# A change to a kernel

A Trainium2 kernel in Tile. Each change is traced through the code before it is run; then its result is given, and at the end why.

## The inputs

From the reference program:

~~~python
D_MODEL = 1024
BATCH = 1
SEQ = 512
DEPTH = 1
CHUNK = 64
Q_BLOCK = 128
MIX_WIDTH = D_MODEL
CONV_CH = MIX_WIDTH // 2
CONV_K = 31
N_HEADS = 8
V_HEAD_DIM = (MIX_WIDTH - CONV_CH) // N_HEADS
QK_NOPE_DIM = 64
QK_ROPE_DIM = 32
QK_HEAD_DIM = QK_NOPE_DIM + QK_ROPE_DIM
Q_LORA_RANK = D_MODEL // 4
KV_LORA_RANK = D_MODEL // 8
ROPE_THETA = 10000.0
IN_WIDTH = 2 * CONV_CH + Q_LORA_RANK + KV_LORA_RANK + QK_ROPE_DIM
N_GROUPS = 4
EXPERTS_PER_GROUP = 8
N_EXPERTS = N_GROUPS * EXPERTS_PER_GROUP
TOP_K = 2
D_EXPERT = D_MODEL // 4
EPS = 1e-6
kernel_name = "hybrid_conv_mla_hmoe_block"
_drawn_inputs = setup_inputs
def setup_inputs(seed: int = 0) -> dict:
    key = jax.random.key(seed)
    ks = jax.random.split(key, 32)
    f32 = jnp.float32
    def nrm(k, shape, scale):
        return jax.random.normal(k, shape, f32) * scale
    def gain(k, n):
        return 1.0 + 0.01 * jax.random.normal(k, (DEPTH, n), f32)
    positions = (jax.random.randint(ks[2], (BATCH, 1), 0, 4096, dtype=jnp.int32)
                 + jnp.arange(SEQ, dtype=jnp.int32)[None, :])
    return {
        "x": nrm(ks[0], (BATCH, SEQ, D_MODEL), 1.0),
        "c": nrm(ks[1], (BATCH, D_MODEL), 1.0),
        "positions": positions,
        "w_ada": nrm(ks[3], (DEPTH, D_MODEL, 6 * D_MODEL), 0.5 * D_MODEL ** -0.5),
        "b_ada": nrm(ks[4], (DEPTH, 6 * D_MODEL), 0.01),
        "norm_mix": gain(ks[5], D_MODEL),
        "w_in": nrm(ks[6], (DEPTH, D_MODEL, IN_WIDTH), D_MODEL ** -0.5),
        "conv_w": nrm(ks[7], (DEPTH, CONV_K, CONV_CH), CONV_K ** -0.5),
        "conv_b": nrm(ks[8], (DEPTH, CONV_CH), 0.01),
        "conv_ln_g": gain(ks[9], CONV_CH),
        "conv_ln_b": nrm(ks[10], (DEPTH, CONV_CH), 0.01),
        "q_a_norm": gain(ks[11], Q_LORA_RANK),
        "w_q_b": nrm(ks[12], (DEPTH, Q_LORA_RANK, N_HEADS * QK_HEAD_DIM), Q_LORA_RANK ** -0.5),
        "kv_a_norm": gain(ks[13], KV_LORA_RANK),
        "w_kv_b": nrm(ks[14], (DEPTH, KV_LORA_RANK, N_HEADS * (QK_NOPE_DIM + V_HEAD_DIM)), KV_LORA_RANK ** -0.5),
        "q_norm": gain(ks[15], QK_HEAD_DIM),
        "k_norm": gain(ks[16], QK_HEAD_DIM),
        "w_out": nrm(ks[17], (DEPTH, MIX_WIDTH, D_MODEL), MIX_WIDTH ** -0.5),
        "norm_ffn": gain(ks[18], D_MODEL),
        "w_group": nrm(ks[19], (DEPTH, D_MODEL, N_GROUPS), D_MODEL ** -0.5),
        "b_group": nrm(ks[20], (DEPTH, N_GROUPS), 0.01),
        "w_expert": nrm(ks[21], (DEPTH, D_MODEL, N_EXPERTS), D_MODEL ** -0.5),
        "b_expert": nrm(ks[22], (DEPTH, N_EXPERTS), 0.01),
        "w_gate_e": nrm(ks[23], (DEPTH, N_EXPERTS, D_MODEL, D_EXPERT), D_MODEL ** -0.5),
        "w_up_e": nrm(ks[24], (DEPTH, N_EXPERTS, D_MODEL, D_EXPERT), D_MODEL ** -0.5),
        "w_down_e": nrm(ks[25], (DEPTH, N_EXPERTS, D_EXPERT, D_MODEL), D_EXPERT ** -0.5),
    }
def setup_inputs(seed=0):
    import zlib
    import numpy as np
    out = dict(_drawn_inputs(seed))
    spreads = {}
    factors = {'b_ada': 5.422,
     'norm_mix': 8.0,
     'conv_b': 8.0,
     'conv_ln_g': 8.0,
     'conv_ln_b': 8.0,
     'q_a_norm': 8.0,
     'kv_a_norm': 8.0,
     'q_norm': 8.0,
     'k_norm': 8.0,
     'norm_ffn': 8.0,
     'b_group': 8.0,
     'b_expert': 8.0}
    for name, (base, spread) in spreads.items():
        noise = np.random.default_rng([zlib.crc32(name.encode()), seed]).standard_normal(out[name].shape)
        drawn = base * np.exp(spread * noise) if base else spread * noise
        out[name] = __import__('jax').numpy.asarray(drawn.astype(out[name].dtype))
    for name, factor in factors.items():
        out[name] = (out[name] * factor).astype(out[name].dtype)
    return out
~~~

## The kernel

This version passes the check below. Parts that the changes do not touch are left out, as marked.

~~~python
import math
from contextlib import ExitStack
from itertools import chain, islice
import numpy as np
import concourse.bass as bass
import concourse.tile as tile
from concourse import mybir
from concourse._compat import with_exitstack
from concourse.masks import make_identity
F32 = mybir.dt.float32
F32R = mybir.dt.float32r
BF16 = mybir.dt.bfloat16
I32 = mybir.dt.int32
AF = mybir.ActivationFunctionType
OP = mybir.AluOpType
# ... lines 16 to 27 left out
EARLY = slice(0, 3), slice(24, 27)
NSTAT, NLONG = 6, 9
NSHORT = 32 - NSTAT - NLONG
CONV_POOL, CONV_PE = (1,), 3
@with_exitstack
def hybrid_block(ctx: ExitStack, tc: tile.TileContext, A, out, dbg=None, stop=None):
# ... lines 34 to 41 left out
            tc.cur_priority = self.p
        def __exit__(self, *a):
            tc.cur_priority = self.old
# ... lines 45 to 51 stand in the diff
    FQ = 0, 1
    F2, F3 = (1, 1, 1, 1), (1, 1, 1, 2)
    WARM = (2, 5, 4, 5, 1, 7)
# ... lines 55 to 58 left out
    REP_AT = 1
    nosync = mybir.DependencyInfo(mybir.DependencyClass.NoSync, mybir.DependencyReason.DATA)
    sync = mybir.DependencyInfo(mybir.DependencyClass.Sync, mybir.DependencyReason.DATA)
# ... lines 62 to 68 stand in the diff
    uid = [0]
    def nm(s):
        uid[0] += 1
# ... lines 72 to 74 left out
    def S(shape, dt=F32):
        return slots.tile(shape, dt, tag="s", name=nm("s"))
    def T(shape=(128, 512), dt=F32):
        return tmp.tile(list(shape), dt, tag="t", name=nm("t"))
    def small(w, dt=F32, bufs=4, tag=None):
        return tmp.tile([128, w], dt, tag=tag or f"sm{w}", name=nm("sm"), bufs=bufs)
    def acc(shape=(128, 512), dt=F32):
        return psum.tile(list(shape), dt, tag="acc", name=nm("acc"), bufs=4)
    def fb(shape=(128, 512), dt=F32):
        return psum.tile(list(shape), dt, tag="f", name=nm("f"), bufs=2)
    def tr(shape=(128, 512), dt=F32):
        return psum.tile(list(shape), dt, tag="tr", name=nm("tr"), bufs=2)
    def C(shape, dt=F32, name=None, uname=None):
        return const.tile(list(shape), dt, tag=name, name=uname or name)
    def mm3(o, lh, ll, rh, rl, start, stop):
        pe.matmul(o, lh, rh, start=start, stop=False)
        pe.matmul(o, lh, rl, start=False, stop=False)
        pe.matmul(o, ll, rh, start=False, stop=stop)
    sm = C([128, _NS], name="smalls")
# ... lines 94 to 101 left out
    def load_x():
        ts = []
        for i in range(2):
            xt = S([128, 2, 1024])
            for s in range(2):
                sp.dma_start(xt[:, s, :], xv[:, 2 * i + s, :])
            ts.append(xt)
# ... lines 109 to 113 left out
    def load_ada(q):
        f, n = ADA[q]
        if n == 1:
            both = S([128, 2, 8, 128])
        for v in (1, 0):
            t = both[:, v] if n == 1 else S([128, 8, 256])
            sp.dma_start(t, w_ada[:, :, v * 1024 + f * 128:v * 1024 + (f + n) * 128])
            ada_a[v, q] = t
    for q, (f, n) in enumerate(ADA):
        load_ada(q)
        if f % 2 == 0:
            win.append(W([128, 2, 672]))
# ... lines 126 to 130 left out
    ident = C([128, 128], name="ident")
    make_identity(nc, ident)
    ones = C([128, 128], name="ones")
    dve.memset(ones, 1.0)
    nhalf = C([128, 8], name="nhalf")
    dve.memset(nhalf, -0.5)
    rsx = C([128, 10], name="rsx")
    ssx = rsx[:, 4:8]
    sel = rsx[:, 8:10]
    G1 = C([128, 8], name="G1")
    H1 = C([128, 8], name="H1")
    dve.tensor_tensor(sel, ident[:, 0:65:64], ident[:, 32:97:64], op=OP.add)
    dve.scalar_tensor_tensor(G1, col("b_sca"), 1.0, col("nm"), op0=OP.add, op1=OP.mult)
    pos = C([128, 4], I32, name="pos")
    pool.dma_start(pos, A["positions"].rearrange("o (t p) -> p (o t)", p=128), allow_slow_non_contiguous=True)
    def mean_eps(ssq, n, scale, eps=EPS):
        t = small(n, tag=f"rs{n}")
# ... lines 148 to 153 left out
    cs = C([128, 8], name="cs")
    act.activation(cs, col("c"), AF.Silu)
    def crep(j):
        return cs[:, j:j + 1].to_broadcast([128, 32])
    xh = [C([128, 2, 1024], name="ud"[i], uname=f"xh{i}") for i in range(2)]
    def x_stats(tt):
        xt = xh[tt // 2][:, tt % 2, :]
        act.activation(xt, xrow(tt), AF.Square, accum_out=ssx[:, tt:tt + 1])
# ... lines 162 to 164 left out
    def ada_mm(q, bank=tr):
        n = 128 * ADA[q][1]
        p = bank()
        for r in range(4):
            for g in range(4):
                j = 2 * r + g % 2
                pe.matmul(p[32 * g:32 * g + 32, :n], crep(j), ada_a[1 - g // 2, q][:, j, :],
                          start=(r == 0), stop=(r == 3), tile_position=(0, 32 * g), skip_group_check=True)
        ada_s[q] = T()
        act.copy(ada_s[q][:, :n], p[:, :n])
    def ada_tr(q, bank=tr):
        p2 = bank()
        for i in range(ADA[q][1]):
            pe.matmul(p2[:, 2 * i:2 * i + 2], ada_s[q][:, 128 * i:128 * (i + 1)], sel, start=True, stop=True, skip_group_check=True)
# ... lines 179 to 182 left out
    hTh = [S([128, 4, 512], F32R) for _ in range(2)]
    hTl = [S([128, 4, 512], F32R) for _ in range(2)]
    whl = {}
    def w_chunk(j):
        q, jj = j // 2, j % 2
        if jj == 0:
            whl[q] = (S([128, 2, 672], F32R), S([128, 2, 672], F32R))
        wh, wl = whl[q]
        act.copy(wh[:, jj], win[q][:, jj])
        dve.tensor_tensor(wl[:, jj], win[q][:, jj], wh[:, jj].bitcast(F32), op=OP.subtract)
    def x_tr(j, pt, tts):
        for tt in tts:
            pe.transpose(pt[:, tt * 128:(tt + 1) * 128], xh[tt // 2][:, tt % 2, j * 128:(j + 1) * 128], ident)
    def h_part(j, pt):
        h = T()
        hh, hl = hTh[j // 4][:, j % 4, :], hTl[j // 4][:, j % 4, :]
        act.activation(hh, pt, AF.Identity, scale=G1[:, j:j + 1], bias=H1[:, j:j + 1])
        dve.tensor_scalar(h, pt, G1[:, j:j + 1], H1[:, j:j + 1], op0=OP.mult, op1=OP.add)
        dve.tensor_tensor(hl, h, hh.bitcast(F32), op=OP.subtract)
    def h_chunk(j):
        w_chunk(j)
        pt = tr()
        x_tr(j, pt, range(4))
        h_part(j, pt)
    def sweep1(j):
# ... lines 208 to 210 left out
        for a in range(2):
            cc = slice(a * 128, (a + 1) * 128)
            mm3(pcv[a], wh[:, jj, cc], wl[:, jj, cc], hh, hl, j == 0, j == 7)
            yield
        for tt in range(4):
            cc = slice(tt * 128, (tt + 1) * 128)
            mm3(pcc[tt][:, :416], hh[:, cc], hl[:, cc], wh[:, jj, 256:], wl[:, jj, 256:], j == 0, j == 7)
            yield
    def run(g, n=100):
        for _ in range(n):
            if next(g, 0) == 0:
                break
    cwh = C([128, 124], name="cwh")
    dve.tensor_scalar(cwh, col("cw"), 0.5, None, op0=OP.mult)
    dw = C([128, 4, 512], name="d", uname="dw")
    rp = S([128, 2048])
    u = S([128, 3, 542])
# ... lines 228 to 245 left out
        act.activation(th, pg, AF.Tanh, scale=0.5)
# ... lines 247 to 252 left out
        (ptaps.append(conv_taps_pool(t)) if t in CONV_POOL else taps.append(conv_taps(t)))
    def load_rep():
        rep.append(C([128, 4, 540], name="u", uname="rep"))
# ... lines 256 to 305 left out
    def rope_tables():
# ... lines 307 to 317 left out
        c1 = 6.28125
# ... lines 319 to 346 left out
    in_order.enter_context(tc.manual_schedule(engines={mybir.EngineType.PE, mybir.EngineType.DVE, mybir.EngineType.Activation}))
    pool_order.enter_context(tc.manual_schedule(engines={mybir.EngineType.Pool}))
# ... lines 349 to 359 left out
    for tt in range(3):
# ... lines 361 to 417 left out
    def load_next():
# ... lines 419 to 423 left out
        elif n < 20:
            part, hf = (n - 15) % 2, (n - 16) // 2
# ... lines 426 to 435 left out
    for tt in range(4):
# ... lines 437 to 442 left out
    for tt in range(4):
# ... lines 444 to 518 left out
    def fill(n=1):
# ... lines 520 to 529 left out
    def c_chunk(c):
        pt = tr()
        for tt in range(4):
# ... lines 533 to 535 left out
        act.activation(t, pt, AF.Copy, scale=g)
# ... lines 537 to 567 left out
    def conv_norm():
        p = fb()
        for t in range(4):
            pe.matmul(p[32 * t:32 * t + 32, :], ones[:, :32], dw[:, t, :], start=True, stop=True,
                      tile_position=(0, 32 * t), skip_group_check=True)
# ... lines 573 to 595 left out
        for tt in range(4):
# ... lines 597 to 626 left out
    def qkv_mm(tt, g):
# ... lines 628 to 669 left out
        act.copy(vt[:, tt, :], pvv)
        return qktok
    def qkv_tr(tt, qktok):
        cc = slice(tt * 128, (tt + 1) * 128)
        for name, tok, dst, g in (("q", qktok[:, 0], qT, "qg"), ("k", qktok[:, 1], kT, "kg")):
            for hh in range(2):
                pt = tr()
                for h in range(4):
                    pe.transpose(pt[:96, h * 128:(h + 1) * 128], tok[:, 4 * hh + h, :], ident)
                i = act.activation(dst[hh][:96, :, cc], pt[:96, :].rearrange("p (h n) -> p h n", h=4), AF.Copy,
                                   scale=col(g)[:96, :])
                mask_rows(dst[hh], (name, hh), i)
                yield i
# ... lines 683 to 688 left out
    for tt in range(4):
# ... lines 690 to 696 left out
        for i, _ in enumerate(qkv_tr(tt, tok)):
# ... lines 698 to 703 left out
    def split_wout(part, hf, hi, lo):
        w = wout[part, hf]
        h, l = who[part, hf] = S([128, 4, 512], F32R), S([128, 4, 512], F32R)
        for k in range(5):
# ... lines 708 to 711 left out
            yield
        load_next()
    po = {}
    def wout_part(tt, hf, ks, start=False, stop=False, cols=slice(0, 512), per=1):
        cc = slice(tt % 2 * 128, tt % 2 * 128 + 128)
        b = tt, hf, cols.start % 512
        if start:
            po[b] = acc()
        for i, (part, k) in enumerate(ks):
            h, l = who[part, hf]
# ... lines 722 to 724 left out
            if (i + 1) % per == 0:
                yield
    KA, KB, KC = [(1, k) for k in range(3)], [(0, k) for k in range(4)], [(1, 3)]
    yT[1] = [S([128, 2, 4, 256], F32R) for _ in range(2)]
    rec = C([128, 8, 4], name="rec")
    last_attn = [None]
    heads = {}
    def scores(h, qt):
        hh, hi = h // 4, h % 4
        if qt == 0:
            heads[h] = dict(rs=small(4, tag="rsum"), mx=small(4, tag="mx"), nb=small(4, tag="nb"), e={})
# ... lines 736 to 741 left out
        e = T()
# ... lines 743 to 745 left out
    def p_tr(h, qt):
        H = heads[h]
        if qt == 0:
            H["pT"] = S([128, 4, 512])
        p = tr()
        for kt in range(qt + 1):
            pe.transpose(p[:, kt * 128:(kt + 1) * 128], H["e"][qt][:, kt * 128:(kt + 1) * 128], ident)
        (dve.tensor_copy if qt in PCOPY else act.copy)(H["pT"][:, :qt + 1, qt * 128:(qt + 1) * 128],
# ... lines 754 to 756 left out
    def attn_out(hp):
        pr = tr()
        for qt in range(4):
            for i in range(2):
                pe.matmul(pr[64 * i:64 * i + 64, qt * 128:(qt + 1) * 128], rec[:, 2 * hp + i, qt:qt + 1].to_broadcast([128, 64]), ident,
                          start=True, stop=True, tile_position=(0, 64 * i), skip_group_check=True)
        rb = T()
        act.copy(rb, pr)
        o = acc()
        for kt in range(4):
            for i in range(2):
                h = 2 * hp + i
                last_attn[0] = pe.matmul(o[64 * i:64 * i + 64, kt * 128:], vt[:, kt, 64 * h:64 * h + 64],
                                         heads[h]["pT"][:, kt, kt * 128:], start=(kt == 0), stop=(kt == 3),
                                         tile_position=(0, 64 * i), skip_group_check=True)
        def finish():
            y = T()
# ... lines 774 to 778 left out
    assert [ORDER.count(k) for k in "els"] == [NSTAT // 2, NLONG // 2, NSHORT // 4]
    LAG = 2
    HI, LO, HI1, LO1 = dve.tensor_copy, pool, act.copy, dve
# ... lines 782 to 821 left out
    wd = A["w_down_e"][0].rearrange("e (p c) d -> e p c d", c=2)
    UE, ULONG, NQ = NSTAT // 2, NLONG // 2, NSHORT // 4
# ... lines 824 to 830 stand in the diff
    def load(key, n):
        e, part = key
        o = Wtile()
        o.room = room.pop(0)
        shape = [128, 2, 1024] if part == "d" else [128, 2, 4, 256]
        o.t = (W if o.room == "r" else S)(shape)
        if isinstance(e, int):
            pick = lambda w: w[e]
        else:
            if part == 0:
                reg_of[e] = sp.value_load(od[0:1, e[1]:e[1] + 1], min_val=0, max_val=31)
# ... lines 842 to 860 left out
    for kind in ORDER:
        n_ = sum(k[0] == kind for k in units)
        if kind == "e":
            u_ = n_, [r_.start + n_ for r_ in EARLY], 2
        elif kind == "l":
            u_ = UE + n_, [("p", P0 + 1 + 2 * n_ + i) for i in range(2)], 2
        elif kind == "s":
            u_ = UX + 1 + n_, [("p", Q0 + 1 + 4 * n_ + i) for i in range(4)], 4
        else:
            u_ = UX, [("p", P0), ("p", Q0)], "x"
        ks = [[(e, part) for e in u_[1]] for part in (0, 1, "d")]
        keys += sum(ks if units else [ks[0], ks[2], ks[1]], [])
        units.append((kind, *u_))
# ... lines 874 to 876 left out
    def loads_upto(n):
        while room and nxt[0] < min(n, len(keys)):
            m = LAST.get(keys[nxt[0]], 1)
            if len(room) < m:
                break
            load_keys(keys[nxt[0]:nxt[0] + m])
# ... lines 883 to 889 stand in the diff
            return C([128] + list(shape), dt, name=nm("r"))
# ... lines 891 to 897 stand in the diff
    pool.dma_start(wr[:, :, 0:4], A["w_group"][0].rearrange("(j p) n -> p j n", p=128))
    pool.dma_start(wr[:, :, 8:40], A["w_expert"][0].rearrange("(j p) n -> p j n", p=128))
# ... lines 900 to 902 left out
    gw = C([128, 2, 1024], name="d", uname="gw")
    ga, gf = gw[:, 0], gw[:, 1]
    for i in range(2):
        for hf in range(2):
            sp.dma_start(gw[:, i, 512 * hf:512 * hf + 512], rows[i][2 * i + hf:2 * i + hf + 1, :].to_broadcast([128, 512]))
    run(split_wout(0, 1, HI1, LO1))
    loads_upto(5)
    prb = tr()
    for j in range(8):
        pe.matmul(prb[:, :40], H2n[:, j:j + 1].to_broadcast([128, 128]), wr[:, j, :], start=(j == 0), stop=(j == 7))
    rbias = C([128, 40], name="rbias")
    dve.tensor_tensor(rbias, prb[:, :40], col("rb"), op=OP.add)
    wrg = wr
    dve.tensor_tensor(wrg, wr, G2n[:, :, None].to_broadcast([128, 8, 40]), op=OP.mult)
    def iota(o, pattern, base, cm=0):
        pool.iota(o, pattern=pattern, base=base, channel_multiplier=cm, allow_small_or_imprecise_dtypes=True)
# ... lines 919 to 931 stand in the diff
    dve.tensor_scalar(tokm, tokid, 1000.0, None, op0=OP.subtract)
    kbase, krow, junk, perm, enum = (R([32])[:32] for _ in range(5))
# ... lines 934 to 947 stand in the diff
    onesb = C([128, 128], BF16, name="onesb")
    dve.memset(onesb, 1.0)
    Mall = C([128, 4, 2, 32], BF16, name="Mall")
    val = R([16])
# ... lines 952 to 954 left out
    ridx = C([128, 8], I32, name="ridx")
    ss2 = R([4, 3])
    dve.memset(ss2, 0.0)
    rs2 = R([4])
    scat = []
    roots = []
    PARTS = {tt: [(0, 512), (512, 1024)] if tt < 3 else [(0, 512), (512, 768), (768, 1024)] for tt in range(4)}
    def x2_part(tt, i):
        xr = xrow(tt)
        c0, c1 = PARTS[tt][i]
        hs, ps = slice(c0, c1), slice(c0 % 512, (c1 - 1) % 512 + 1)
        m = T()[:, :c1 - c0]
        dve.tensor_tensor(m, po[tt, c0 // 512, ps.start][:, ps], ga[:, hs], op=OP.mult)
        dve.tensor_tensor(xr[:, hs], xr[:, hs], m, op=OP.add)
        jk = T()[:, :c1 - c0]
        act.activation(jk, xr[:, hs], AF.Square, accum_out=ss2[:, tt, i:i + 1])
        if c1 == 1024:
            st = small(1, tag="st", bufs=2)
            dve.tensor_reduce(st, ss2[:, tt, :], axis=AX.X, op=OP.add)
            roots.append(rstd(rs2[:, tt:tt + 1], st, 1, 1.0 / 1024))
    routed = {}
    plt = []
    def route(tt):
        xr = xrow(tt)
        xc = xr.rearrange("p (q j) -> p j q", j=8)
        if not plt:
            plt.append(fb([128, 4, 40]))
        pl = plt[0][:, tt, :]
        for c0, c1 in PARTS[tt]:
            js = range(c0 // 128, c1 // 128)
            pt = tr()
            for i, j in enumerate(js):
                pe.transpose(pt[:, i * 128:(i + 1) * 128], xr[:, j * 128:(j + 1) * 128], ident)
            xT = T()
            act.copy(xT[:, :c1 - c0], pt[:, :c1 - c0])
            yield
            for i, j in enumerate(js):
                pe.matmul(pl, xT[:, i * 128:(i + 1) * 128], wrg[:, j, :], start=(tt == 0 and j == 0), stop=(j == 7), skip_group_check=True)
            yield
        for hf in range(2):
            xp = T((128, 512))
            act.activation(xp.rearrange("p (j q) -> p j q", j=4), xc[:, 4 * hf:4 * hf + 4, :], AF.Copy, scale=rs2[:, tt:tt + 1])
            act.dma_start(xg[tt * 128:(tt + 1) * 128, 512 * hf:512 * hf + 512], xp)
        L = small(40, tag="L", bufs=4)
        dve.scalar_tensor_tensor(L, pl, rs2[:, tt:tt + 1], rbias, op0=OP.mult, op1=OP.add)
        m8 = small(8, tag="m8", bufs=8)
        i8 = small(8, mybir.dt.uint32, tag="i8", bufs=8)
        dve.max(m8, L[:, :8])
        dve.max_index(i8, m8, L[:, :8])
        pen = small(4, tag="pen", bufs=2)
        dve.tensor_tensor(pen, i4, i8[:, 0:1].to_broadcast([128, 4]), op=OP.not_equal)
        elm = small(32, tag="elm", bufs=2)
        dve.scalar_tensor_tensor(elm.rearrange("p (g e) -> p g e", e=8), pen[:, :, None].to_broadcast([128, 4, 8]), -1e30,
                                 L[:, 8:40].rearrange("p (g e) -> p g e", e=8), op0=OP.mult, op1=OP.add)
        e8 = small(8, tag="m8", bufs=8)
        j8 = small(8, mybir.dt.uint32, tag="i8", bufs=8)
        dve.max(e8, elm)
        dve.max_index(j8, e8, elm)
        M = Mall[:, tt]
        dve.tensor_tensor(M, i32[:, None, :].to_broadcast([128, 2, 32]), j8[:, 0:2, None].to_broadcast([128, 2, 32]), op=OP.is_equal)
        yield
        pk = tr()
# ... lines 1017 to 1019 left out
        if tt == 3:
            cnt.append(tr())
            for t in range(8):
                pe.matmul(cnt[0][:32, :32], onesb[:, :32], Mall[:, t // 2, t % 2, :], start=(t == 0), stop=(t == 7))
        mr = small(2, tag="mr", bufs=2)
        first_two = slice(EARLY[0].start, EARLY[1].start + 1, EARLY[1].start - EARLY[0].start)
        dve.tensor_tensor(mr, M[:, 0, first_two], M[:, 1, first_two], op=OP.add)
        dve.tensor_scalar(mr, mr, rs2[:, tt:tt + 1], None, op0=OP.mult)
        rh = R([2, 32])
        dve.tensor_scalar(rh, M, tokm[:, tt:tt + 1], None, op0=OP.mult)
        oh0[tt] = R([128]) if tt < 2 else small(128, tag="oh0", bufs=2)
        o = oh0[tt].rearrange("p (e q) -> p e q", e=2)
        i64b = i64[:, None, :].to_broadcast([128, 2, 64])
        dve.tensor_tensor(o, i64b, pk[:, first_two, None].to_broadcast([128, 2, 64]), op=OP.is_equal)
        dve.tensor_tensor(o, o, mr[:, :, None].to_broadcast([128, 2, 64]), op=OP.mult)
        rk = small(2, tag="rk", bufs=4)
# ... lines 1036 to 1043 stand in the diff
    def order_keys():
        dve.scalar_tensor_tensor(krow, cnt[0][:32, :32], 32.0, kbase, op0=OP.mult, op1=OP.add)
        dve.scalar_tensor_tensor(junk, krow, 1.0, ident[:32, :32], op0=OP.mult, op1=OP.mult, accum_out=kcol)
        dve.scalar_tensor_tensor(junk, krow, kcol, ones[:32, :32], op0=OP.is_gt, op1=OP.mult, accum_out=place_of)
        dve.tensor_scalar(enum, e32, place_of, ecol, op0=OP.is_equal, op1=OP.mult)
# ... lines 1049 to 1055 stand in the diff
        if not pg:
            pg.extend([acc(), acc()])
        for hf in range(2):
            pe.matmul(pg[hf], oh0[tt], xrow(tt)[:, 512 * hf:512 * hf + 512], start=(tt == 0), stop=(tt == 3), skip_group_check=True)
            yield
    pst = []
    def place(tt, o, r):
        if not pst:
            pst.append(fb())
# ... lines 1065 to 1090 stand in the diff
        for tt in range(4):
            L, m8, e8, j8, M, rh, rk, hot = routed[tt]
            dve.tensor_scalar(ng[:, tt, 0:1], m8[:, 0:1], -1.0, None, op0=OP.mult)
            dve.tensor_scalar(ng[:, tt, 1:2], e8[:, 0:1], -1.0, None, op0=OP.mult)
        for tt in range(4):
            L, m8, e8, j8, M, rh, rk, hot = routed[tt]
            jk3 = small(4, tag="jk3", bufs=2)
            act.activation(jk3, L[:, :4], AF.Exp, bias=ng[:, tt, 0:1], accum_out=gs[:, tt, 0:1])
            act.activation(gs[:, tt, 1:2], e8[:, 1:2], AF.Exp, bias=ng[:, tt, 1:2])
        den = R([4])
        dve.scalar_tensor_tensor(den, gs[:, :, 1], 1.0, gs[:, :, 0], op0=OP.add, op1=OP.mult)
        dve.reciprocal(valv[:, :, 0, 1], den)
        dve.tensor_tensor(valv[:, :, 1, 1], valv[:, :, 0, 1], gs[:, :, 1], op=OP.mult)
        ov = R([4, 2])
# ... lines 1105 to 1129 stand in the diff
                                            in_=valv[:, tt, k, :], in_offset=None, bounds_check=NROW - 1, oob_is_err=False)
                for o in scat:
                    tc.declare_no_dep(d.ins, o.ins, reason="rows of other tokens")
                scat.append(d)
    def steps(main, n, side, m):
# ... lines 1135 to 1140 stand in the diff
        todo.append((n, len(todo), f))
    for tt in range(4):
        step = lambda k=1, tt=tt: run(rs_[tt], k)
        places = lambda tt=tt: (place(tt, 0, routed[tt][5]), tt < 3 and by_expert(tt, 0, routed[tt][5]))
        n = 5 * tt + (5 if tt < 3 else 8)
        for d, f in ((0, lambda tt=tt: x2_part(tt, 0)), (D0, step), (D1, step)):
            at(n + d, f)
        if tt < 3:
            n = 31 + 8 * tt
# ... lines 1150 to 1160 stand in the diff
                 *[wout_part(tt, 1, KA + KC + KB, True, True) for tt in range(3)],
                 *[wout_part(3, 1, ks, ks[0][0] == 1, ks[0][0] == 0, slice(256 * i, 256 * i + 256), 2)
                   for ks in (KA + KC, KB) for i in range(2)])
# ... lines 1164 to 1173 left out
    sidx = C([128, 16], I32, name="sidx")
    first_rows = dve.tensor_scalar(sidx[:, :UE], pst[0][:, :UE], 1000.0, None, op0=OP.add)
    dve.tensor_scalar(sv[:, :UE, 0], pst[0][:, :UE], 1000.0, None, op0=OP.add)
# ... lines 1177 to 1187 stand in the diff
        dve.tensor_scalar(xn[:32, 4:5], place_of, Q0 - 0.5, 32.0, op0=OP.is_gt, op1=OP.mult)
        dve.tensor_scalar(xn[:32, 5:6], place_of, float(P0), -32.0, op0=OP.is_equal, op1=OP.mult)
        dve.tensor_tensor(xn[:32, 4:5], xn[:32, 4:5], xn[:32, 5:6], op=OP.add)
        dve.tensor_tensor(xn[:32, 0:1], nkey, xn[:32, 4:5], op=OP.add)
        dve.tensor_scalar(xe[:32], thr[:32], xn[:32, 0:1], None, op0=OP.is_lt)
        dve.tensor_reduce(xn[:32, 1:2], xe[:32], axis=AX.X, op=OP.add)
        xb = C([128, 2], BF16, name="xb")
        dve.tensor_copy(xb[:32], xn[:32, 1:2].to_broadcast([32, 2]))
        yield
        pcn2 = acc()
        pe.matmul(pcn2[:32, :2], ltri[:32, :32], xb[:32], start=True, stop=True)
        yield
        i24 = tokrow[:, :NOVER]
        dve.tensor_copy(xn[:32, 2:3], pcn2[:32, 0:1])
        dve.tensor_tensor(xn[:32, 3:4], xn[:32, 1:2], xn[:32, 2:3], op=OP.add)
        tab = R([2 * NOVER + 8])
        dve.memset(tab[:32], 0.0)
        dve.tensor_copy(tab[:32, 2 * NOVER:2 * NOVER + 1], xn[:32, 1:2])
        ta, tb = R([NOVER]), R([NOVER])
        dve.tensor_scalar(ta[:32], i24[:32], xn[:32, 2:3], None, op0=OP.is_ge)
        dve.scalar_tensor_tensor(ta[:32], i24[:32], xn[:32, 3:4], ta[:32], op0=OP.is_lt, op1=OP.mult)
        dve.tensor_scalar(tab[:32, 0:NOVER], ta[:32], ecol, None, op0=OP.mult)
        dve.tensor_scalar(tb[:32], i24[:32], xn[:32, 2:3], 64.0, op0=OP.subtract, op1=OP.mult)
        dve.tensor_scalar(xn[:32, 5:6], ecol, 512.0, 32.0 + 64.0 - NROW, op0=OP.mult, op1=OP.add)
        dve.tensor_tensor(xn[:32, 5:6], xn[:32, 5:6], xn[:32, 4:5], op=OP.subtract)
        dve.tensor_scalar(tb[:32], tb[:32], xn[:32, 5:6], None, op0=OP.add)
        dve.tensor_tensor(tab[:32, NOVER:2 * NOVER], tb[:32], ta[:32], op=OP.mult)
        yield
        pov = acc()
        pe.matmul(pov[:, :2 * NOVER + 8], ones[:32, :], tab[:32, :], start=True, stop=True)
        yield
        ov = R([2 * NOVER + 1])
        dve.tensor_copy(ov, pov[:, :2 * NOVER + 1])
        dve.tensor_scalar(ov[:, NOVER:2 * NOVER], ov[:, NOVER:2 * NOVER], NROW - 64.0, None, op0=OP.add)
        dve.tensor_copy(oi[:, :2 * NOVER + 1], ov)
    def gather(idx, buf, n):
        return pool.indirect_dma_start(out=buf, out_offset=None, in_=xg,
                                       in_offset=bass.IndirectOffsetOnAxis(ap=idx, axis=0), bounds_check=511, oob_is_err=False)
    class Unit:
        def __init__(self, kind, tokf, gate, buf, weights, first=False):
# ... lines 1228 to 1236 stand in the diff
                for j in range(4):
                    pe.transpose(pt[:, j * n:(j + 1) * n], chunks[:n, 4 * hf + j, :], ident[:n, :n])
# ... lines 1239 to 1253 stand in the diff
            for j in range(8):
                if j == 4 and between:
                    between()
                for o_, w_, i in self.pieces:
                    w = self.weights(i, j // 4)
                    sl = slice(o_, o_ + w_)
                    pe.matmul(gu[sl, :], self.hg[:, j, sl], w.t[:, :, j % 4, :],
                              start=(j == 0), stop=(j == 7), tile_position=(0, o_), skip_group_check=True)
            sl = T()
            act.activation(sl[:n, :256], gu[:n, :256], AF.Silu)
            self.a = sl[:n, 256:].rearrange("p (c q) -> p c q", c=2)
            dve.tensor_tensor(self.a, sl[:n, :256].rearrange("p (q c) -> p c q", c=2), gu[:n, 256:].rearrange("p (q c) -> p c q", c=2),
                              op=OP.mult)
        def turn(self):
            n = self.n
            pt = tr()
            for c in range(2):
                pe.transpose(pt[:, n * c:n * c + n], self.a[:, c, :], ident[:n, :n])
            self.aT = T()
            act.copy(self.aT[:, :2 * n], pt[:, :2 * n])
        def down(self, eng=pool):
            n = self.n
            self.yhl = S([128, 2, 1024], F32R)
            for hf in range(2):
                hs = slice(512 * hf, 512 * hf + 512)
                o = acc()
                for c in range(2):
                    for o_, w_, i in self.pieces:
                        w = self.weights(i, "d")
                        pe.matmul(o[o_:o_ + w_, :], self.aT[:, n * c + o_:n * c + o_ + w_], w.t[:, c, hs],
                                  start=(c == 0), stop=(c == 1), tile_position=(0, o_), skip_group_check=True)
                yf = T()
                dve.scalar_tensor_tensor(yf[:n], o[:n], self.gate, gf[:n, hs], op0=OP.mult, op1=OP.mult)
# ... lines 1287 to 1299 stand in the diff
                    sp.dma_start(out[0, tt * 128:(tt + 1) * 128, 512 * hf:512 * hf + 512], xr)
                yield
    def table_rows(o, reg, n):
# ... lines 1303 to 1312 stand in the diff
            return
        _, pr_, es, kind = units[n_]
        buf = gb[:, n_ % 2, :]
        if n_:
            gather(sidx[:, pr_:pr_ + 1], buf, 128)
        rows_of[n_] = (kind, sv[:, pr_, 0:1], sv[:, pr_, 1:2], buf, lambda i, part: Wt[es[i], part],
                       n_ == 0)
    def start(n_):
        if n_ >= len(units):
            return None
        u_ = Unit(*rows_of[n_])
        fetch(n_ + 2)
        return u_
    pool_order.enter_context(tc.manual_schedule(engines={mybir.EngineType.Pool}))
    fetch(0)
    fetch(1)
    loads_upto(len(keys))
    cur = start(0)
# ... lines 1331 to 1377 stand in the diff
        room += r_
        loads_upto(len(keys))
        prev, cur = cur, nxt_u
# ... lines 1381 to 1386 stand in the diff
            o = Wtile()
            o.t = W([128, 2, 1024] if part == "d" else [128, 2, 4, 256])
# ... lines 1389 to 1396 left out
        ot_ = small(2, tag="ovt", bufs=2)
        oix = small(1, I32, tag="ovi", bufs=2)
        table_rows(ot_[:64], pool.value_load(oi[0:1, NOVER + k:NOVER + k + 1], min_val=0, max_val=NROW - 64), 64)
        dve.tensor_copy(oix[:64], ot_[:64, 0:1])
        buf = gb[:, 0, :]
        gather(oix[:64], buf[:64], 64)
        u_ = Unit(1, ot_[:64, 0:1], ot_[:64, 1:2], buf, lambda i, part: Wo[part])
        u_.complete()
# ... lines 1405 to 1411 stand in the diff
            over_body(k)
            if k < NOVER - 1:
# ... lines 1414 to 1418 left out
def pack(inputs):
# ... lines 1420 to 1424 left out
    nat = lambda v: np.ascontiguousarray(v.reshape(-1, 128).T)
# ... lines 1426 to 1466 left out
    a.update(pack(inputs))
    return a
# ... lines 1469 to 1475 stand in the diff
        args[name] = nc.dram_tensor(f"in_{name}_dram", a.shape, mybir.dt.from_np(a.dtype), kind="ExternalInput").ap()
    out = nc.dram_tensor("out_0_dram", (1, 512, 1024), F32, kind="ExternalOutput").ap()
# ... lines 1478 to 1481 left out
~~~

## The check

Each version is built for the chip and then run in the instruction-level simulator with its race detector on. The run must end, and the outputs must be finite and agree with the reference within bounds. A version can fail by a data race, a semaphore race, a deadlock, NaN or inf, wrong values, a read of memory that it has not written, or a refusal by the build. The simulator fills memory that was never written with NaN and refuses most reads of bytes that still belong to an earlier tile. Tile gives a tile its slot at its first write; tiles of one tag take their slots in the order in which the code first writes them, while other ready work may be reordered; a deadlock over slots is found when the kernel is built.

## Change 1, to the kernel above

~~~diff
--- before.py
+++ after.py
@@ -45,7 +45,7 @@
     def dump(name, ap):
         if name in dbg:
             nc.gpsimd.dma_start(dbg[name], ap)
-    NW, NSL = 4, 17
+    NW, NSL = 4, 18
     RD = 0, 1
     TK, TQ = 1, 2
     PT = 0
@@ -62,7 +62,7 @@
     const = ctx.enter_context(tc.tile_pool(name="const", bufs=1))
     ring = ctx.enter_context(tc.tile_pool(name="ring", bufs=NW))
     slots = ctx.enter_context(tc.tile_pool(name="slots", bufs=NSL))
-    tmp = ctx.enter_context(tc.tile_pool(name="tmp", bufs=6))
+    tmp = ctx.enter_context(tc.tile_pool(name="tmp", bufs=7))
     psum = ctx.enter_context(tc.tile_pool(name="psum", bufs=1, space=PS))
     dram = ctx.enter_context(tc.tile_pool(name="dram", bufs=1, space=bass.MemoryType.DRAM))
     ctx.enter_context(tc.manual_schedule(engines={mybir.EngineType.SP}))
@@ -824,7 +824,7 @@
     UX = UE + ULONG
     UO = UX + 1 + NQ
     P0, Q0 = NSTAT, NSTAT + NLONG
-    room = ["r"] * 4 + ["s"] * 14
+    room = ["r"] * 4 + ["s"] * 15
     Wt, reg_of = {}, {}
     class Wtile:
         pass
@@ -883,7 +883,7 @@
             nxt[0] += m
     dve.scalar_tensor_tensor(G2, G2, 1.0, col("nf"), op0=OP.add, op1=OP.mult)
     dve.scalar_tensor_tensor(G2n, G2n, 1.0, col("nfn"), op0=OP.add, op1=OP.mult)
-    rt = C([128, 2160], name="u", uname="rt")
+    rt = C([128, 2416], name="u", uname="rt")
     rpos = [0]
     def R(shape, dt=F32):
         if dt != F32:
@@ -891,7 +891,7 @@
         n = int(np.prod(shape))
         o = rt[:, rpos[0]:rpos[0] + n]
         rpos[0] += (n + 7) // 8 * 8
-        assert rpos[0] <= 2160
+        assert rpos[0] <= 2416
         return o if len(shape) == 1 else o.rearrange("p (a b) -> p a b", b=shape[1])
     wr = R([8, 40])
     pool.memset(wr, 0.0)
@@ -919,13 +919,9 @@
     NROW = 32 * 512
     table = dram.tile([NROW, 2], F32, tag="table", name="table")
     xg = dram.tile([512, 1024], F32, tag="xg", name="xg")
-    tfill = T([128, NROW // 128, 2])
-    dve.memset(tfill[:, :, 0], 1000.0)
-    dve.memset(tfill[:, :, 1], 0.0)
-    fill = pool.dma_start(table.rearrange("(p a) b -> p a b", p=128), tfill)
     tokrow = R([512])
     iota(tokrow, [[1, 512]], 0)
-    i4, i32, i64 = tokrow[:, :4], tokrow[:, :32], tokrow[:, :64]
+    i4, i32, i64, i96 = (tokrow[:, :n] for n in (4, 32, 64, 96))
     tokid = R([4])
     iota(tokid, [[128, 4]], 0, 1)
     tokm = R([4])
@@ -934,14 +930,13 @@
     cols4 = R([8])
     kcol, place_of, ecol, nkey = (cols4[:32, i:i + 1] for i in range(4))
     sv = R([16, 2])
-    Vt = rt[:32, :128]
+    Vt = rt[:32, :192]
     i32, e32 = tokrow[:, :32], tokrow[:32, :32]
     iota(ecol, [[0, 1]], 0, 1)
     dve.tensor_scalar(kbase, e32, -1.0, 31.0, op0=OP.mult, op1=OP.add)
     for r_ in EARLY:
         dve.tensor_scalar(kbase[:, r_], e32[:, r_], -20000.0, 1e6, op0=OP.mult, op1=OP.add)
     od = C([32, 32], I32, name="od")
-    ox = C([32, 1], I32, name="ox")
     ltri = C([128, 128], BF16, name="ltri")
     pool.memset(ltri, 1.0)
     pool.affine_select(ltri, ltri, pattern=[[1, 128]], compare_op=OP.is_gt, fill=0.0, base=0, channel_multiplier=-1)
@@ -1036,8 +1031,8 @@
         for k in range(2):
             jk2 = small(32, tag="jk2", bufs=2)
             dve.scalar_tensor_tensor(jk2, M[:, k], 1.0, pk[:, :32], op0=OP.mult, op1=OP.mult, accum_out=rk[:, k:k + 1])
-        hot = R([2, 64])
-        dve.tensor_tensor(hot, i64b, rk[:, :, None].to_broadcast([128, 2, 64]), op=OP.is_equal)
+        hot = R([2, 96])
+        dve.tensor_tensor(hot, i96[:, None, :].to_broadcast([128, 2, 96]), rk[:, :, None].to_broadcast([128, 2, 96]), op=OP.is_equal)
         routed[tt] = L, m8, e8, j8, M, rh, rk, hot
         yield
     pg, oh0, cnt = [], {}, []
@@ -1049,7 +1044,6 @@
     def order_out():
         pe.matmul(cnt[0][:32, 128:160], ones[:32, :32], enum, start=False, stop=True, skip_group_check=True)
         dve.tensor_copy(od, cnt[0][:32, 128:160])
-        dve.tensor_scalar(ox, cnt[0][:32, 128 + P0:129 + P0], 512.0, 32.0, op0=OP.mult, op1=OP.add)
         dve.tensor_scalar(perm, e32, place_of, None, op0=OP.is_equal)
         dve.scalar_tensor_tensor(junk, cnt[0][:32, :32], 1.0, ident[:32, :32], op0=OP.mult, op1=OP.mult, accum_out=nkey)
     def first_unit(tt):
@@ -1065,26 +1059,25 @@
         hot = routed[tt][-1]
         for k in range(2):
             for h in range(2):
-                pe.matmul(pst[0][64 * h:64 * h + 64, o:o + UE], hot[:, k, :], r[:, k, EARLY[h]],
+                pe.matmul(pst[0][64 * h:64 * h + 64, o:o + UE], hot[:, k, :64], r[:, k, EARLY[h]],
                           start=(tt == 0 and k == 0 and o == 0), stop=(tt == 3 and k == 1), tile_position=(0, 64 * h),
                           skip_group_check=True)
     def by_expert(tt, o, r):
         hot = routed[tt][-1]
         for k in range(2):
-            pe.matmul(pst[0][:32, 128 + o:192 + o], r[:, k, :], hot[:, k, :], start=False, stop=(tt == 3 and k == 1),
+            pe.matmul(pst[0][:32, 128 + o:224 + o], r[:, k, :], hot[:, k, :], start=False, stop=(tt == 3 and k == 1),
                       tile_position=(0, 0), skip_group_check=True)
     def by_unit(o):
-        v = Vt[:, o:o + 64]
-        c = 256 + o
+        v = Vt[:, 96 * o:96 * o + 96]
+        c = 320 + 16 * o
+        def to(r0, n, c0, c1, v_, p):
+            pe.matmul(pst[0][r0:r0 + n, c + c0:c + c1], v_, p, start=False, stop=True, tile_position=(0, r0), skip_group_check=True)
         for h in range(2):
-            pe.matmul(pst[0][64 * h:64 * h + 64, c:c + ULONG], v, perm[:, P0 + 1 + h:Q0:2],
-                      start=False, stop=True, tile_position=(0, 64 * h), skip_group_check=True)
-        pe.matmul(pst[0][:64, c + ULONG:c + ULONG + 1], v, perm[:, P0:P0 + 1],
-                  start=False, stop=True, tile_position=(0, 0), skip_group_check=True)
+            to(64 * h, 64, 0, ULONG, v[:, :64], perm[:, P0 + 1 + h:Q0:2])
+        to(0, 64, ULONG, ULONG + 1, v[:, :64], perm[:, P0:P0 + 1])
+        to(64, 32, ULONG, ULONG + 1, v[:, 64:], perm[:, P0:P0 + 1])
         for i in range(4):
-            x_ = i < 2
-            pe.matmul(pst[0][32 * i:32 * i + 32, c + ULONG + x_:c + UO - UE], v[:, :32], perm[:, Q0 + 1 + i - 4 * (not x_)::4],
-                      start=False, stop=True, tile_position=(0, 32 * i), skip_group_check=True)
+            to(32 * i, 32, ULONG + (i < 3), UO - UE, v[:, :32], perm[:, Q0 + (i + 1) % 4::4] if i < 3 else perm[:, Q0::4])
     def gates():
         gs = R([4, 2])
         ng = R([4, 2])
@@ -1105,25 +1098,31 @@
         for tt in range(4):
             L, m8, e8, j8, M, rh, rk, hot = routed[tt]
             dve.tensor_tensor(rh, M, valv[:, tt, :, 1:2].to_broadcast([128, 2, 32]), op=OP.mult)
+        yield
+        for tt in range(4):
+            place(tt, 64, routed[tt][5])
+            by_expert(tt, 96, routed[tt][5])
+        dve.tensor_copy(sv[:, :UE, 1], pst[0][:, 64:64 + UE])
+        dve.tensor_copy(Vt[:, 96:], pst[0][:32, 224:320])
+        yield
+        by_unit(1)
+        dve.tensor_copy(sv[:, UE:UO, 1], pst[0][:, 336:336 + UO - UE])
+        for tt in range(4):
+            L, m8, e8, j8, M, rh, rk, hot = routed[tt]
             rx = ov[:, tt, :]
             dve.scalar_tensor_tensor(rx, j8[:, 0:2], 512.0, rk, op0=OP.mult, op1=OP.add)
             dve.tensor_scalar(rk, rk, 31.5, 1e6, op0=OP.is_lt, op1=OP.mult)
             dve.scalar_tensor_tensor(ridx[:, 2 * tt:2 * tt + 2], rx, 32.0, rk, op0=OP.subtract, op1=OP.add)
         yield
-        for tt in range(4):
-            place(tt, 64, routed[tt][5])
-            by_expert(tt, 64, routed[tt][5])
-        dve.tensor_copy(sv[:, :UE, 1], pst[0][:, 64:64 + UE])
-        dve.tensor_copy(Vt[:, 64:], pst[0][:32, 192:256])
-        yield
-        by_unit(64)
-        dve.tensor_copy(sv[:, UE:UO, 1], pst[0][:, 320:320 + UO - UE])
-        yield
     def rows_by_unit():
         by_unit(0)
-        dve.tensor_scalar(sidx[:, UE:UO], pst[0][:, 256:256 + UO - UE], 1000.0, None, op0=OP.add)
-        dve.tensor_scalar(sv[:, UE:UO, 0], pst[0][:, 256:256 + UO - UE], 1000.0, None, op0=OP.add)
+        dve.tensor_scalar(sidx[:, UE:UO], pst[0][:, 320:320 + UO - UE], 1000.0, None, op0=OP.add)
+        dve.tensor_scalar(sv[:, UE:UO, 0], pst[0][:, 320:320 + UO - UE], 1000.0, None, op0=OP.add)
     def scatter():
+        tfill = T([128, NROW // 128, 2])
+        dve.memset(tfill[:, :, 0], 1000.0)
+        dve.memset(tfill[:, :, 1], 0.0)
+        pool.dma_start(table.rearrange("(p a) b -> p a b", p=128), tfill)
         for tt in range(4):
             for k in range(2):
                 d = pool.indirect_dma_start(out=table, out_offset=bass.IndirectOffsetOnAxis(ap=ridx[:, 2 * tt + k:2 * tt + k + 1], axis=0),
@@ -1135,6 +1134,8 @@
         for _ in range(m):
             run(main, n)
             run(side, 1)
+    gb = S([128, 2, 1024])
+    pool.memset(gb, 0.0)
     rs_ = [route(tt) for tt in range(4)]
     todo = []
     def at(n, f):
@@ -1150,11 +1151,14 @@
             for d, f in ((0, lambda tt=tt: x2_part(tt, 1)), (D0, step), (D1, lambda step=step: step(2)), (D2 if tt < 2 else 8.5, step),
                          (D3 if tt < 2 else 11.5, places)):
                 at(n + d, f)
+    def first_rows_out():
+        act.copy(gb[:, 0, :512], pg[0])
+        dve.tensor_copy(gb[:, 0, 512:], pg[1])
     rows0 = chain(*[first_unit(tt) for tt in range(3)])
     last_rows = first_unit(3)
     for n, f in ((53, lambda: x2_part(3, 1)), (53, lambda: run(rows0, 2)), (55, lambda: x2_part(3, 2)), (55.1, step),
                  (55.6, lambda: run(rows0, 1)), (55.8, step), (56, step), (56.1, lambda: run(rows0, 1)), (57, lambda: step(2)),
-                 (58, lambda: run(rows0, 2)), (60, step), (61, lambda: run(last_rows)), (62, places)):
+                 (58, lambda: run(rows0, 2)), (60, step), (61, lambda: (run(last_rows), first_rows_out())), (62, places)):
         at(n, f)
     todo.sort()
     main = chain(*[wout_part(tt, 0, (KB if tt < 3 else KA + KB) + KC, tt == 3, True) for tt in range(4)],
@@ -1177,11 +1181,11 @@
     order_keys()
     order_out()
     by_expert(3, 0, routed[3][5])
-    dve.tensor_copy(Vt[:, :64], pst[0][:32, 128:192])
+    dve.tensor_copy(Vt[:, :96], pst[0][:32, 128:224])
     NOVER = 24
     oi = C([128, 2 * NOVER + 8], I32, name="oi")
     def over_table():
-        rpos[0] = 128
+        rpos[0] = 192
         thr = R([8])
         iota(thr, [[64, 8]], 64)
         xe, xn = R([8]), R([6])
@@ -1228,9 +1232,6 @@
             self.pieces, self.gate, self.buf, self.weights = PIECES[kind], gate, buf, weights
             n = self.n = sum(self.pieces[-1][:2])
             self.hg = hg
-            if first:
-                act.copy(buf[:, :512], pg[0])
-                dve.tensor_copy(buf[:, 512:], pg[1])
             chunks = buf.rearrange("p (q j) -> p j q", j=8) if first else buf.rearrange("p (j q) -> p j q", j=8)
             for hf in range(2):
                 pt = tr()
@@ -1239,15 +1240,16 @@
                 if hf == 0:
                     for j in range(4):
                         act.activation(self.hg[:, j, :n], pt[:, j * n:(j + 1) * n], AF.Identity, scale=G2[:, j:j + 1], bias=H2[:, j:j + 1])
-            self.rest = pt, tokf
+            self.pt, self.tokf = pt, tokf
+        def one_hot(self):
+            self.ot = T((128, 512), F32R)
+            dve.tensor_scalar(self.ot[:self.n], tokrow[:self.n], self.tokf, None, op0=OP.is_equal)
         def complete(self):
-            pt, tokf = self.rest
+            pt = self.pt
             n = self.n
             h4 = self.hg[:, 4:, :n]
             dve.tensor_tensor(h4, pt[:, :4 * n].rearrange("p (j q) -> p j q", j=4), G2[:, 4:, None].to_broadcast([128, 4, n]), op=OP.mult)
             dve.tensor_tensor(h4, h4, H2[:, 4:, None].to_broadcast([128, 4, n]), op=OP.add)
-            self.ot = T((128, 512), F32R)
-            dve.tensor_scalar(self.ot[:n], tokrow[:n], tokf, None, op0=OP.is_equal)
         def gate_up(self, between=None):
             n = self.n
             gu = acc()
@@ -1287,13 +1289,16 @@
                 act.copy(self.yhl[:n, 0, hs], yf[:n])
                 eng.tensor_tensor(self.yhl[:n, 1, hs], yf[:n], self.yhl[:n, 0, hs].bitcast(F32), op=OP.subtract)
                 yield
-    def combine(u_, banks=None, store=False):
+    def combine(us, banks=None, store=False):
+        for u_ in us:
+            u_.one_hot()
         for hf in range(2):
             for tt in range(4):
                 o = banks[tt]() if banks else fb()
-                for k in range(2):
-                    pe.matmul(o, u_.ot[:u_.n, tt * 128:(tt + 1) * 128], u_.yhl[:u_.n, k, 512 * hf:512 * hf + 512],
-                              start=(k == 0), stop=(k == 1))
+                for m, u_ in enumerate(us):
+                    for k in range(2):
+                        pe.matmul(o, u_.ot[:u_.n, tt * 128:(tt + 1) * 128], u_.yhl[:u_.n, k, 512 * hf:512 * hf + 512],
+                                  start=(m == 0 and k == 0), stop=(m == len(us) - 1 and k == 1))
                 xr = xrow(tt)[:, 512 * hf:512 * hf + 512]
                 dve.tensor_tensor(xr, xr, o, op=OP.add)
                 if store:
@@ -1303,10 +1308,7 @@
         d = pool.dma_start(o, table[bass.ds(reg, n)])
         for o in scat:
             tc.add_manual_dep(d.ins, o.ins.name, sync, reason="table")
-    gb = S([128, 2, 1024])
     hg = ga.rearrange("p (j q) -> p j q", j=8)
-    clear = pool.memset(gb, 0.0)
-    tc.add_manual_dep(clear.ins, roots[-1].ins.name, nosync, reason="off the routing's way")
     rows_of = {}
     def fetch(n_):
         if n_ >= len(units):
@@ -1331,47 +1333,39 @@
     cur.complete()
     gate = gates()
     run(gate, 1)
-    comb, side, prev = iter(()), over_table(), None
-    xrows = small(2, tag="xrows", bufs=1)
+    comb, done, side, prev = iter(()), [], over_table(), None
     for n_ in range(len(units)):
         last = n_ == len(units) - 1
         if last:
             run(comb)
             run(prev.down())
-            comb = combine(prev)
-        cur.gate_up(lambda: (run(comb, 8 if last else 2), n_ or rows_by_unit()))
-        if n_ == 0:
-            run(gate, 1)
-            scatter()
-        run(comb, 2)
+            comb = combine([prev])
+        cur.gate_up(lambda: last and run(comb))
+        if n_ == 1:
+            run(gate)
         nxt_u = start(n_ + 1)
-        run(comb)
         if nxt_u:
             nxt_u.complete()
         if n_ == 0:
-            run(gate)
+            rows_by_unit()
         if last:
             cur.turn()
-            down, comb = cur.down(dve), combine(cur, (fb, fb, tr, tr), True)
+            down, comb = cur.down(dve), combine([cur], (fb, fb, tr, tr), True)
             for hf in range(2):
                 run(down, 1)
                 run(comb, 4)
             break
         if prev:
             run(prev.down())
-            comb = combine(prev)
+            done.append(prev)
+        cur.turn()
+        if len(done) == 2:
+            comb, done = combine(done), []
+        run(comb, 4)
+        if n_ > 1:
             run(side, 1)
-        cur.turn()
-        run(comb, 2)
-        if prev:
-            run(side, 1)
-        if n_ == 3:
-            table_rows(xrows[64:96], pool.value_load(ox[0:1, 0:1], min_val=0, max_val=NROW - 512 + 32), 32)
-        if n_ == 5:
-            dve.tensor_copy(sidx[64:96, UX:UX + 1], xrows[64:96, 0:1])
-            dve.tensor_copy(sv[64:96, UX, :], xrows[64:96])
         r_ = [Wt[e, part].room for part in (0, 1) for e in units[n_][2]]
-        if n_ < 2:
+        if n_ < 3:
             r_.remove("s")
         if n_:
             r_ += [Wt[e, "d"].room for e in units[n_ - 1][2]]
@@ -1381,6 +1375,8 @@
     pool_order.close()
     in_order.close()
     def over_body(k):
+        if k == 0:
+            scatter()
         reg = sp.value_load(oi[0:1, k:k + 1], min_val=0, max_val=31)
         Wo = {}
         for part in (0, 1, "d"):
@@ -1405,7 +1401,7 @@
         u_.gate_up()
         u_.turn()
         run(u_.down())
-        run(combine(u_))
+        run(combine([u_]))
     n_over = nc.values_load(oi[0:1, 2 * NOVER:2 * NOVER + 1], min_val=0, max_val=NOVER)
     def nest(k):
         with tc.If(n_over > k):
@@ -1469,7 +1465,7 @@
 def kernel(**inputs):
     import concourse.bacc as bacc
     from concourse.bass_utils import run_bass_kernel_spmd
-    nc = bacc.Bacc("TRN2", target_bir_lowering=False, num_devices=1)
+    nc = bacc.Bacc("TRN2", target_bir_lowering=False, num_devices=1, dynamic_dma_scratch_size=4096)
     arrays, args = {}, {}
     for name, a in arrays_of(inputs).items():
         arrays[f"in_{name}_dram"] = a
~~~

### Trace

**Step 1. The hunks, in order.**
- NSL 17 to 18 (tag `s`), tmp bufs 6 to 7 (tag `t`), `room` 14 to 15 "s".
- `rt` 2160 to 2416 floats (tag `u`), with its assert.
- `tfill` and the table fill move into `scatter`. `i96` is new and `Vt` becomes 192 wide. `ox` is gone and `hot` becomes [2, 96].
- `place` slices `hot` to 64. `by_expert` uses PSUM columns 128:224 and 224:320. `by_unit` uses 320 and 336.
- `gates` is reordered, and `rows_by_unit` reads column 320.
- `gb` and its memset move before the routing. `first_rows_out` copies `pg` into `gb`.
- `over_table` sets `rpos[0] = 192`.
- `one_hot` is split off from `complete`, and `combine` takes a list.
- The main loop is rewritten: `rows_by_unit` leaves the `gate_up` callback, `xrows` is gone, and a room is removed for `n_ < 3`.
- `scatter` runs in `over_body(0)`, and the DMA scratch is 4096.

**Step 2. Space.** Growth is 8192 bytes (one slot of 2048 floats), 2048 bytes (one T) and 1024 bytes (`u`: 2416 floats against 2160), 11264 in all. The new argument lowers the scratch from the 16 KiB carveout that the Trainium skill's SBUF page gives to 4096, freeing 12288. `ox` and `xrows` also go. The growth is covered.

**Step 3. Does the smaller scratch hold the Pool descriptors?** The largest visible Pool loads are `wr[:, :, 8:40]` and `wr[:, :, 0:4]`, each 128 x 8 = 1024 runs, about 64 per engine. The skill does not give a count for a 4 KiB ring. The printed lines show no overflow; this stays a small risk.

**Step 4. `R` offsets.**
- `wr` 0..320, `tokrow` 320..832, `tokid` 832..840, `tokm` 840..848.
- Five 32s to 1008, `cols4` to 1016, `sv` to 1048, `val` to 1064, `ss2` (12 rounded to 16) to 1080, `rs2` to 1088.
- Route: 4 x 64 + 2 x 128 + 4 x 192 = 1280, to 2368.
- Gates: `gs`, `ng`, `den`, `ov` at 8 each, to 2400.

The assert at 2416 holds with 16 spare. The old sum was 2144 against 2160, the same 16 spare, so any hidden `R` takes at most 16 floats.

**Step 5. PSUM columns of `pst`.** UE = 3, ULONG = 4, UO = 12, so UO - UE = 9. `by_unit(0)` fills 320:329 and `by_unit(1)` 336:345, under 512. For i = 0..2, `perm[:, Q0 + (i + 1) % 4::4]` starts at 16, 17 or 18 and has 4 columns, matching 325:329. For i = 3, `perm[:, Q0::4]` is 15, 19, 23, 27, 31: 5 columns for 324:329. Column 324 gets partitions 0..63, 64..95 and 96..127 from three matmuls in separate quadrants. `start=True` occurs only in the first `place`, so no sums are cleared later. Shapes and bits agree.

**Step 6. Slots for `yhl`.** At n_=2, `down(1)` runs and `combine([0, 1])` does 4 of its 8 steps. At n_=3, `down(2)` takes a third `yhl` before the other 4 steps. Does it have a slot? `r_.remove("s")` for `n_ < 3` gives up three rooms, at n_=0, 1 and 2, ahead of `down(0)`, `down(1)` and `down(2)`. 15 - 3 = 12 rooms, 3 `yhl`, `gb` and two x tiles give 18. At n_=4 the first pair is finished. No deadlock shows here.

**Step 7. The early `gb`.** The memset precedes both `first_rows_out` copies, and these follow `run(last_rows)`, which stops `pg`. `Unit(..., first=True)` then reads `gb[:, 0]`. The write precedes the read under the same name.

**Step 8. `over_table` regions.** Starting at 192: `thr` to 200, `xe` to 208, `xn` to 216, `tab` (56) to 272, `ta` to 296, `tb` to 320, and `ov` (49 rounded to 56) 320..376. The old start of 128 ended at 312. Does `ov` now lie on live bytes? `tokrow` starts at 320, or at most 336 with a hidden `R`. `dve.tensor_copy(ov, pov[:, :2 * NOVER + 1])` overwrites `tokrow[0:49]` on all partitions. The side generator has four yields and runs from n_=2, so this copy comes at n_=6. Every later `one_hot` compares `tokrow[:self.n]` with `tokf`. Columns 0..48 then hold expert numbers, table rows and a count, so tokens 0..48 lose or gain contributions. That is a finite error on every schedule.

**Step 9. `rows_by_unit` against its readers.** The loop at n_=0 now reads `cur.gate_up(lambda: last and run(comb))`, `nxt_u = start(n_ + 1)`, `nxt_u.complete()`, and only then `rows_by_unit()`. `start(1)` calls `fetch(n_ + 2)`, that is `fetch(3)`, which issues `gather(sidx[:, pr_:pr_ + 1], buf, 128)`. Which column is it? The ORDER assert allows only NSTAT // 2 = 3 units of kind "e". In the passing version the gathers of `fetch(1)` and `fetch(2)` (from `start(0)`) and unit 0's read of its `sv` column in `complete` came before `rows_by_unit`, and only columns `:UE` were written then, so those three are the "e" units. Unit 3 is therefore of another kind with `pr_` at least 3.

**Step 10. Does anything write that column earlier?** `sidx` is a const tile with its own tag. `first_rows` writes `sidx[:, :UE]`, columns 0..2. The only writer of `sidx[:, UE:UO]` is `rows_by_unit`. The removed callback `n_ or rows_by_unit()` ran it at j == 4 of `gate_up` for unit 0, before `start(1)`. Now the gather is recorded before the write, so Tile sees a write after a read and makes the write wait for the gather. The gather always takes 128 indices from never-written bytes. With `oob_is_err=False`, a garbage index above 511 could be skipped, leaving unit 1's rows in `gb[:, 1]`, which would be wrong values instead.

**Step 11. Gates and scatter.** `run(gate)` at n_=1 comes after `rows_by_unit` and before `down(0)`, so `sv[:, :UE, 1]` is ready. `ridx` and `valv` survive to `over_body(0)`. The fill and the scatters both write `table`, so they are ordered, and `table_rows` waits on `scat`.

**Step 12. Weighing.** Two faults are certain. The earlier is the gather for unit 3, issued at n_=0 with indices from unwritten `sidx` columns. The later is `ov` over `tokrow` at n_=6, giving wrong values. The forecast is a read of never-written memory. Wrong values are the alternative if the simulator lets the index read through.

Verdict before the run: it reads memory that it has not written, or goes out of bounds (chance of passing: 3 in 100).

### Result

The version read memory that it had not written, or went out of bounds.

~~~text
RuntimeError: Attempt to read data for sbuf tensor sidx_2771 (id: 391) accessed memory that's uninitialized
~~~

## Trying a fix

Steps 9 and 10 found it: `sidx_2771` is `sidx`, whose unwritten columns from `UE` feed `fetch(3)`, called by `start(1)` ahead of `rows_by_unit()`. The write must come before that call. Step 8's overwrite of `tokrow` by `ov` is mended too.

~~~diff
--- before.py
+++ after.py
@@ -1221,4 +1221,5 @@
         pe.matmul(pov[:, :2 * NOVER + 8], ones[:32, :], tab[:32, :], start=True, stop=True)
         yield
+        rpos[0] = 192
         ov = R([2 * NOVER + 1])
         dve.tensor_copy(ov, pov[:, :2 * NOVER + 1])
@@ -1342,4 +1343,6 @@
             comb = combine([prev])
         cur.gate_up(lambda: last and run(comb))
+        if n_ == 0:
+            rows_by_unit()
         if n_ == 1:
             run(gate)
@@ -1347,6 +1350,4 @@
         if nxt_u:
             nxt_u.complete()
-        if n_ == 0:
-            rows_by_unit()
         if last:
             cur.turn()
~~~

`rows_by_unit()` now writes columns 3 to 11 before `fetch(3)` reads one. `ov` takes 192:241, over `thr`, `xe`, `xn` and part of `tab`, all read before its copy, and leaves `tokrow` whole. No tile is added and no tile's first write moves, so slots stay as built. The remaining risk is a later fault in the paired `combine` or in the late `scatter`, neither of which the first run reached. Chance of passing: 81 in 100.

The patched version passed the check.

The run confirms in the simulator, not on a chip, that `sidx` is written before `fetch(3)` reads it, and nothing behind it failed. The patch cures the fault. It gives up the change's placing of `by_unit(0)` behind unit 1's transposes, so these now queue after its matmuls. The `ov` hunk was not tested alone, so it is not proven. The late `scatter` runs only where `n_over` exceeds 0, which the result does not show.

## Why change 1 failed

The deciding rule comes from the code and the message: Tile orders accesses as recorded, so it cannot make an earlier-recorded gather wait for a later write, and the simulator refuses the uninitialized read. Before the change, the callback `n_ or rows_by_unit()` inside `gate_up` ran ahead of `start(1)`.

A chip would be harmed too (not run). Leftover bytes would choose rows of `xg`, or be skipped above 511, while `sv` later names the right tokens for those wrong rows.

The trace in hindsight. The forecast before the run was right, and steps 9 and 10 decided it. `ORDER` is left out. Step 9 inferred from the passing kernel's early reads and its three "e" units that unit 3 needs a later column, and that inference holds. The result settles step 12's doubt whether the simulator would let the index read through: it refused.

Step 8's second fault stands by the code, though no run showed it: `ov` at 320..376 covers `tokrow[0:49]`, or somewhat fewer columns if the parts left out hold an `R` before `tokrow`. The patched version restarts the cursor at 192 before `ov`, so the copy falls on scratch that has been read. That it builds bears out the slot count of step 6, since a deadlock over slots is found at the build. For the 4096-byte scratch of step 3 its pass shows that no fault appeared in the build or in the simulator; it was not run on a chip.

To carry over. When a call that fills an index tile is moved in a prefetching loop, list each prefetch with the column it reads and check that each column's fill is recorded before the first prefetch that reads that column. When a scratch cursor's restart point rises, add up the region again against the first live tile behind it.
